# A change to a kernel

A Trainium2 kernel in Tile. Each change is traced through the code before it is run; then its result is given, and at the end why.

## The inputs

From the reference program:

~~~python
D_MODEL = 1024
BATCH = 1
SEQ = 512
DEPTH = 1
DEC_BATCH = 1
DEC_SEQ = 64
PAST_LEN = 1024
CHUNK = 64
D_MIX = D_MODEL
N_HEADS = 8
HEAD_DIM = 64
ATTN_DIM = N_HEADS * HEAD_DIM
IDX_HEADS = 8
IDX_DIM = 64
TOPK_MAX = 256
CONV_DIM = D_MIX - ATTN_DIM
CONV_WIDTH = 31
D_FF = 4 * D_MODEL
Q_BLOCK = CHUNK
EPS = 1e-6
NEG_INF = -1e30
PROJ_SIZES = (ATTN_DIM, ATTN_DIM, ATTN_DIM, IDX_HEADS * IDX_DIM, IDX_DIM, IDX_HEADS, CONV_DIM, CONV_DIM)
PROJ_DIM = int(sum(PROJ_SIZES))
PROJ_SPLITS = tuple(int(v) for v in np.cumsum(PROJ_SIZES)[:-1])
kernel_name = "hybrid_dsa_conformer_stream_step"
_drawn_inputs = setup_inputs
def setup_inputs(seed: int = 0) -> dict:
    key = jax.random.key(seed)
    ks = jax.random.split(key, 24)
    nrm = lambda k, shape, scale: jax.random.normal(k, shape, jnp.float32) * scale
    return {
        "x_prompt": nrm(ks[0], (BATCH, SEQ, D_MODEL), 1.0),
        "x_sample": nrm(ks[1], (DEC_BATCH, DEC_SEQ, D_MODEL), 1.0),
        "c_prompt": nrm(ks[2], (BATCH, D_MODEL), 1.0),
        "c_sample": nrm(ks[3], (DEC_BATCH, D_MODEL), 1.0),
        "cache_k": nrm(ks[4], (DEPTH, DEC_BATCH, PAST_LEN, N_HEADS, HEAD_DIM), 1.0),
        "cache_v": nrm(ks[5], (DEPTH, DEC_BATCH, PAST_LEN, N_HEADS, HEAD_DIM), 1.0),
        "cache_kidx": nrm(ks[6], (DEPTH, DEC_BATCH, PAST_LEN, IDX_DIM), 1.0),
        "state_conv": nrm(ks[7], (DEPTH, DEC_BATCH, CONV_WIDTH - 1, CONV_DIM), 0.5),
        "w_ada": nrm(ks[8], (DEPTH, D_MODEL, 6 * D_MODEL), 0.5 * D_MODEL ** -0.5),
        "b_ada": nrm(ks[9], (DEPTH, 6 * D_MODEL), 0.02),
        "norm1_g": 1.0 + nrm(ks[10], (DEPTH, D_MODEL), 0.02),
        "w_in": nrm(ks[11], (DEPTH, D_MODEL, PROJ_DIM), D_MODEL ** -0.5),
        "conv_w": nrm(ks[12], (DEPTH, CONV_WIDTH, CONV_DIM), CONV_WIDTH ** -0.5),
        "conv_b": nrm(ks[13], (DEPTH, CONV_DIM), 0.02),
        "conv_ln_g": 1.0 + nrm(ks[14], (DEPTH, CONV_DIM), 0.02),
        "conv_ln_b": nrm(ks[15], (DEPTH, CONV_DIM), 0.02),
        "w_out": nrm(ks[16], (DEPTH, D_MIX, D_MODEL), D_MIX ** -0.5),
        "norm2_g": 1.0 + nrm(ks[17], (DEPTH, D_MODEL), 0.02),
        "w_ff1": nrm(ks[18], (DEPTH, D_MODEL, D_FF), D_MODEL ** -0.5),
        "w_ff2": nrm(ks[19], (DEPTH, D_FF, D_MODEL), D_FF ** -0.5),
        "final_g": 1.0 + nrm(ks[20], (D_MODEL,), 0.02),
    }
def setup_inputs(seed=0):
    import zlib
    import numpy as np
    out = dict(_drawn_inputs(seed))
    spreads = {}
    factors = {'cache_k': 3.119,
     'norm1_g': 2.803,
     'conv_b': 8.0,
     'conv_ln_g': 26.945,
     'conv_ln_b': 25.196,
     'norm2_g': 6.245,
     'final_g': 8.379}
    for name, (base, spread) in spreads.items():
        noise = np.random.default_rng([zlib.crc32(name.encode()), seed]).standard_normal(out[name].shape)
        drawn = base * np.exp(spread * noise) if base else spread * noise
        out[name] = __import__('jax').numpy.asarray(drawn.astype(out[name].dtype))
    for name, factor in factors.items():
        out[name] = (out[name] * factor).astype(out[name].dtype)
    return out
~~~

## The kernel

This version passes the check below. Parts that the changes do not touch are left out, as marked.

~~~python
from contextlib import ExitStack
import concourse.bass as bass
import concourse.tile as tile
from concourse import mybir
from concourse._compat import with_exitstack
FT = mybir.dt.float32
FR = mybir.dt.float32r
BF = mybir.dt.bfloat16
I32 = mybir.dt.int32
AF = mybir.ActivationFunctionType
OP = mybir.AluOpType
AX = mybir.AxisListType
D = 1024
NK = 8
SEQ, SAMP = 512, 64
TOK = SEQ + SAMP
HALF = TOK // 2
JS = (slice(0, HALF), slice(HALF, TOK))
LS = (slice(0, 320), slice(320, TOK))
LT = ((0, 128), (128, 128), (256, 64), (320, 128), (448, 128))
SEGS = (((0, HALF, 0),), ((0, SEQ - HALF, 0), (SEQ - HALF, HALF, 1)))
PAST = 1024
KEYS = PAST + SAMP
KH = KEYS // 2
CH = ((0, 512), (512, 1024), (1024, KEYS))
NKEY = (128, 256, 384, 512)
TOPS = 256
FF = 4096
NP_ = 4
KP = FF // 128 // NP_
W = 31
ADA = 10
VEC, PEC = (0, 3), (1, 2)
P = dict(PRW=30, TPE=5, CS0=43, KYW=5, TAP=2, T0=20, IDX=2, TKS=12, ATT=4, SMP=6, MOD=21, CPW=15, MODL=6, S0=4, KEYW=5, TAPW=8, SCW=14, MODW=20, QIW=6, CSW=16, TKW=9, TK2=2, TKP=2, ATW=6, SMW=6, TT=3, CN1=8, CN2=21, CN3=8, RT=3, CNW=17)
HALO = W - 1
UW = HALO + SEQ + HALO + SAMP
CW = UW - HALO
CT = CW // 3
RW = CT + 28
EPS = 1e-6
NEG = -1e30
SENT = -3e38
FMAX = 3.4028234663852886e38
BIG = 1e33
SLOPES = [2.0 ** -(h + 1) for h in range(8)]
C_Q, C_K, C_V, C_QI, C_KI, C_GA, C_GB = 0, 512, 1024, 1536, 2048, 2120, 2632
WI_SCALE = 0.3535533845424652 * 0.125
SH1, SC1, G1, SH2, SC2, G2 = range(6)
R_B, R_G1, R_G2, R_CB, R_LG, R_LB, R_N = 0, 48, 56, 64, 68, 72, 76
A, B, S = slice(0, 64), slice(64, 128), slice(SEQ, TOK)
def f(ap):
    return ap.bitcast(FT)
def pump(g, n):
    for _ in range(n):
        next(g, None)
def chain(*gs):
    for g in gs:
        yield from g
@with_exitstack
def step_kernel(ctx: ExitStack, tc: tile.TileContext, io):
    nc = tc.nc
    act, dve, pool, pe = nc.scalar, nc.vector, nc.gpsimd, nc.tensor
    def new_pool(stack, name, bufs=1):
        return stack.enter_context(tc.tile_pool(name=name, bufs=bufs, reuse_waits="tile"))
    cst = new_pool(ctx, "cst")
    wgt = new_pool(ctx, "wgt", 2)
    med = new_pool(ctx, "med", 8)
    sml = new_pool(ctx, "sml", 8)
    big = new_pool(ctx, "big", 13)
    ps = ctx.enter_context(tc.tile_pool(name="ps", bufs=1, space=bass.MemoryType.PSUM))
    def mt(shape, dt, name, tag="m", bufs=2):
        return med.tile(shape, dt, name=name, tag=tag, bufs=bufs)
    def bank(tag, bufs):
        return ps.tile([128, 512], FT, name="ps_" + tag, tag=tag, bufs=bufs)
    def p_acc():
        return bank("acc", 3)
    def p_lg():
        return bank("lg", 2)
    def p_tp():
        return bank("tp", 2)
    def p_av():
        return bank("av", 1)
    def copy_to(eng, out, in_, scale=None):
        if eng is act:
            act.activation(out, in_, AF.Copy, scale=1.0 if scale is None else scale)
        elif eng is pool:
            pool.tensor_scalar(out, in_, 1.0, 1.0, op0=OP.mult, op1=OP.mult)
        elif scale is None:
            eng.tensor_copy(out, in_)
        else:
            eng.tensor_scalar(out, in_, scale, None, op0=OP.mult)
    def sub(eng, out, a, b):
        eng.tensor_tensor(out, a, b, op=OP.subtract)
    x_p, x_s = io["x_prompt"][0], io["x_sample"][0]
    w_ada, w_in, w_out = io["w_ada"][0], io["w_in"][0], io["w_out"][0]
    w_ff1, w_ff2 = io["w_ff1"][0], io["w_ff2"][0]
    def xtile(i):
        return (x_p[128 * i:128 * i + 128], 128) if i < 4 else (x_s, SAMP)
    start = ExitStack()
    stp = new_pool(start, "start")
    rows = stp.tile([128, 128], FT, name="rows")
    crow = stp.tile([16, 128], FT, name="crow")
# ... lines 103 to 107 left out
    for i in range(5):
        src, n = xtile(i)
        t = stp.tile([128, D], FT, name=f"xtok{i}")
# ... lines 111 to 115 left out
    BLOCKS = ((0, 2), (2, 2), (4, 2), (6, 1), (7, 1))
    def load_block(b):
        f0, nf = BLOCKS[b]
        tiles = []
        for v in range(2):
            for kh in range(2):
                t = stp.tile([128, 4, 256], FT, name="ada", tag="ada", bufs=ADA)[:, :, :128 * nf]
                c0 = 1024 * v + 128 * f0
                nc.sync.dma_start(t, w_ada[512 * kh:512 * kh + 512, c0:c0 + 128 * nf].rearrange("(k p) c -> p k c", p=128))
                tiles.append(t)
        return tiles
    wraw = {}
    def load_w(name, src, r0, c0, n=128):
        raw = wgt.tile([128, NK, 128], FT, name="wraw", tag="wraw", bufs=3)
        nc.sync.dma_start(raw[:, :, :n], src[r0:r0 + 1024, c0:c0 + n].rearrange("(k p) c -> p k c", p=128))
        wraw[name] = (raw, n)
    def split_w(name, hi=None, lo=None, eng=pool):
        raw, n = wraw.pop(name)
        if hi is None:
            hi = wgt.tile([128, NK, 128], FR, name="whi", tag="whi", bufs=2)
            lo = wgt.tile([128, NK, 128], FR, name="wlo", tag="wlo", bufs=2)
        copy_to(act, hi[:, :, :n], raw[:, :, :n])
        sub(eng, lo[:, :, :n], raw[:, :, :n], f(hi[:, :, :n]))
        return hi, lo, n
    small = stp.tile([128, 2, 512], FT, name="small")
# ... lines 141 to 156 left out
    ident = cst.tile([128, 128], FT, name="ident")
    par = cst.tile([128, 128], FT, name="par")
    ones = cst.tile([128, 128], FT, name="ones")
    onec = cst.tile([128, 128], FT, name="onec")
    eps = cst.tile([128, 1], FT, name="eps")
    jp = stp.tile([128, 128], FT, name="jp")
# ... lines 163 to 172 left out
    cs = cst.tile([128, NK, 32], FT, name="cs")
    pool.memset(cs, 0.0)
    cols = cst.tile([128, 128], FT, name="cols")
    def columns():
        t = p_tp()
        pe.transpose(t[:, :16], crow, ident[:16, :16])
        for s in range(2):
            act.activation(cs[:, :, s], t[:, 8 * s:8 * s + 8], AF.Silu)
        t = p_tp()
        pe.transpose(t[:, :R_N], rows[:R_N, :], ident[:R_N, :R_N])
        copy_to(dve, cols[:, :R_N], t[:, :R_N])
    mod = cst.tile([128, 6, 2, 8], FT, name="mod")
    sel = cst.tile([128, 2, 2], FT, name="sel")
    iv = ident.rearrange("p (v h x) -> p v h x", h=2, x=32)
    dve.tensor_tensor(sel, iv[:, :, 0, 0:2], iv[:, :, 1, 0:2], op=OP.add)
    def mod_steps(g, f0, nf, operand):
# ... lines 189 to 200 left out
        for c in range(nf):
            pe.matmul(t[:, 4 * c:4 * c + 4], lhsT=m[:, 128 * c:128 * c + 128], rhs=sel, start=True, stop=True)
        r = slice(f0, f0 + nf)
        src = t[:, :4 * nf].rearrange("p (c v s) -> p v s c", v=2, s=2)
        def both(c0):
            return cols[:, None, c0:c0 + nf].to_broadcast([128, 2, nf])
        for v in range(2):
            dve.tensor_tensor(mod[:, 2 * g + v, :, r], src[:, v], both(R_B + 16 * g + 8 * v + f0), op=OP.add)
        if g != 1:
            o = mod[:, SC1 if g == 0 else SC2, :, r]
            dve.scalar_tensor_tensor(o, o, 1.0, both((R_G1 if g == 0 else R_G2) + f0), op0=OP.add, op1=OP.mult)
    ssq = cst.tile([128, 8], FT, name="ssq")
    hat = stp.tile([128, NK, TOK], FT, name="hat")
    def rms(i):
        t, n = xt[i]
        junk = mt([128, D], BF, "junk")
        r = ssq[:n, i:i + 1]
        act.activation(junk[:n], t[:n], AF.Square, accum_out=r)
        act.activation(r, r, AF.Sqrt, bias=eps[:n], scale=1.0 / D)
        dve.reciprocal(r, r)
        dve.tensor_scalar(t[:n], t[:n], r, None, op0=OP.mult)
    def turn_in(i):
        t, n = xt[i]
        for b in range(2):
            p = p_lg() if b else p_acc()
            for c in range(4):
                k = 4 * b + c
                pe.transpose(p[:, n * c:n * c + n], t[:n, 128 * k:128 * k + 128], ident[:n, :n])
            copy_to(act if b else dve, hat[:, 4 * b:4 * b + 4, 128 * i:128 * i + n],
                    p[:, :4 * n].rearrange("p (k c) -> p k c", k=4))
    hT = []
    def modulate(k):
        h = big.tile([128, 2, TOK], FR, name="h", tag="b")
        full = mt([128, TOK], FT, "hfull")
        for s, r in ((0, slice(0, SEQ)), (1, S)):
            a, b = mod[:, SC1, s, k:k + 1], mod[:, SH1, s, k:k + 1]
            act.activation(h[:, 0, r], hat[:, k, r], AF.Identity, scale=a, bias=b)
            dve.tensor_scalar(full[:, r], hat[:, k, r], a, b, op0=OP.mult, op1=OP.add)
        sub(dve, h[:, 1, :], full, f(h[:, 0, :]))
        hT.append(h)
    def mm3(out, w, src, cs_, first, last):
        hi, lo = w
        pe.matmul(out, lhsT=hi, rhs=src[:, 0, cs_], start=first, stop=False)
        pe.matmul(out, lhsT=hi, rhs=src[:, 1, cs_], start=False, stop=False)
        pe.matmul(out, lhsT=lo, rhs=src[:, 0, cs_], start=False, stop=last)
    behind = [None]
    raws, ready, side, flags = [], [], [], set()
    def w_cols(c0):
        return w_in[:, c0:c0 + 128].rearrange("(k p) c -> p k c", p=128)
    def w_rows(hf, mm):
        return w_out[512 * hf:512 * hf + 512, 256 * mm:256 * mm + 256].rearrange("(k p) c -> p k c", p=128)
    def f_rows(src, r0, c0):
        return src[r0:r0 + 1024, c0:c0 + 128].rearrange("(k p) c -> p k c", p=128)
    order = [w_cols(C_QI + 128 * p) for p in range(4)]
    for c in (1, 2, 3):
        order += [w_cols(C_GB + 128 * c), w_cols(C_GA + 128 * c)]
    for p in range(4):
        order += [w_cols(c0 + 128 * p) for c0 in (C_V, C_K, C_Q)]
    order += [w_rows(hf, mm) for hf in (1, 0) for mm in range(4)]
    for part in range(NP_):
        order += [f_rows(w_ff1, 0, 128 * (KP * part + m)) for m in range(KP)]
        order += [f_rows(w_ff2, 128 * KP * part, 128 * m) for m in range(NK)]
    stay = []
    def fetch():
        if order:
            raw = wgt.tile([128, 1024], FT, name="wraw", tag="wraw", bufs=3)
            src = order.pop(0)
            nc.sync.dma_start(raw.rearrange("p (k c) -> p k c", k=src.shape[1]), src)
            raws.append(raw)
    def split():
        if raws:
            raw = raws.pop(0)
            hi, lo = stay.pop(0)() if len(stay) > len(raws) + len(order) else [
                wgt.tile([128, 1024], FR, name=nm, tag=nm, bufs=2) for nm in ("whi", "wlo")]
            for c in (slice(0, 512), slice(512, 1024)):
                copy_to(act, hi[:, c], raw[:, c])
                behind[0] = pool.tensor_tensor(lo[:, c], raw[:, c], f(hi[:, c]), op=OP.subtract).ins
            ready.append((hi, lo))
    def take():
        fetch()
        w = ready.pop(0)
        split()
        return w
    def spawn(g, wait=1):
        side.append([wait, g])
    def tick():
        for e in list(side):
            e[0] -= 1
            if e[0] <= 0:
                try:
                    e[0] = next(e[1]) or 1
                except StopIteration:
                    side.remove(e)
    def until(cond):
        while not cond():
            tick()
    def mtile(evac):
        hi, lo = take()
        for j in range(2):
            t = p_acc()
            for k in range(NK):
                c = slice(128 * k, 128 * k + 128)
                mm3(t[:, :HALF], (hi[:, c], lo[:, c]), hT[k], JS[j], k == 0, k == NK - 1)
                tick()
            evac(j, t[:, :HALF], JS[j])
    def evac_stack(dst, scale):
        def go(j, p, cs_):
            copy_to(act, dst[A, 0, cs_], p[A], scale)
            copy_to(act, dst[B, 1, cs_], p[B], scale)
            for o, s, hi in ((dst[B, 0, cs_], A, dst[A, 0, cs_]), (dst[A, 1, cs_], B, dst[B, 1, cs_])):
                if scale is None:
                    sub(dve, o, p[s], f(hi))
                else:
                    dve.scalar_tensor_tensor(o, p[s], scale, f(hi), op0=OP.mult, op1=OP.subtract)
        return go
    kiw = mt([128, TOK], FT, "kiw")
    kip = big.tile([128, 2, TOK], FR, name="kip", tag="b")
    def evac_ki(j, p, cs_):
        copy_to(dve, kiw[:72, cs_], p[:72])
        copy_to(act, kip[A, 0, cs_], p[A])
        copy_to(act, kip[B, 0, cs_], p[A])
        sub(dve, kip[A, 1, cs_], p[A], f(kip[A, 0, cs_]))
        sub(dve, kip[B, 1, cs_], p[A], f(kip[A, 0, cs_]))
    banks = []
    fw = {}
    def first_w(m, eng):
        hl = [stp.tile([128, NK, 128], FR, name=f"fw{m}{z}") for z in range(2)]
        fw[m] = split_w(("ki", "gb0", "ga0")[m], *hl, eng=eng)
    def front(b):
        f0, nf = BLOCKS[b]
        g = mod_steps(0, f0, nf, lambda v, kh, kk: ada[b][2 * v + kh][:, kk, :])
        next(g)
        yield
        pump(g, 1)
        for k in range(f0, f0 + nf):
            modulate(k)
            yield
    def products(k, *ms):
        h = hT[k]
        for i in ((0, 1), (2,)):
            for m in ms:
                hi, lo, n = fw[m]
                for j in range(2):
                    t = banks[2 * m + j][:n, :HALF]
                    for z in i:
                        w, x = ((hi, 0), (lo, 0), (hi, 1))[z]
                        pe.matmul(t, lhsT=w[:, k, :n], rhs=h[:, x, JS[j]], start=k + z == 0, stop=k == NK - 1 and z == 2)
    cw = cst.tile([128, 4, W], FT, name="cw")
    us = cst.tile([128, 4, 32], FT, name="us")
    wcol = cst.tile([128, 128], FT, name="wcol")
    i4 = cst.tile([128, 32], FT, name="i4")
# ... lines 352 to 372 left out
    for i in range(5):
# ... lines 374 to 377 left out
        turn_in(i)
    def step(*todo):
        if not banks:
            banks.extend([p_acc(), p_acc(), p_acc(), p_lg(), p_lg(), p_av()])
        for e in todo:
            if isinstance(e, int):
                next(fr[e])
            else:
                products(*e)
# ... lines 387 to 400 left out
    ckr = big.tile([128, 8, 2, 64], FT, name="ckr", tag="b")
# ... lines 402 to 413 left out
    drm = mid.enter_context(tc.tile_pool(name="drm", bufs=1, space=bass.MemoryType.DRAM))
    def dt_(shape, dt, name):
        return mdp.tile(shape, dt, name=name, tag="d", bufs=7)
    def conv_pe(c):
# ... lines 418 to 420 left out
        ud = drm.tile([128, UW + 4], FT, name="ud", tag="ud", bufs=2)
# ... lines 422 to 440 left out
    yc = [mdp.tile([128, CW], FT, name=f"yc{c}") for c in range(4)]
    def glu_evac(c):
        u[c] = mdp.tile([128, UW + 4], FT, name="u", tag="u", bufs=4)
# ... lines 444 to 448 left out
        def evac_gb(j, p, cs_):
            act.activation(sig[:, cs_], p, AF.Sigmoid)
        def evac_ga(j, p, cs_):
            for a, b, s in SEGS[j]:
                o = HALO + HALF * j + a + HALO * s
                dve.tensor_tensor(u[c][:, o:o + b - a], p[:, a:b], sig[:, HALF * j + a:HALF * j + b], op=OP.mult)
        return evac_gb, evac_ga
    def conv_state(c):
        t = p_tp()
        for s, o in enumerate((SEQ, SEQ + HALO + SAMP)):
            pe.transpose(t[:HALO, 128 * s:128 * s + 128], u[c][:, o:o + HALO], ident)
        m = mt([128, 2, 128], FT, "cso")
        copy_to(act, m[:HALO], t[:HALO, :256].rearrange("p (s x) -> p s x", s=2))
        for s, nm in enumerate(("conv_prompt", "conv_sample")):
            nc.sync.dma_start(io[nm][0, 0][:, 128 * c:128 * c + 128], m[:HALO, s])
        yield
    def glu(c):
        evac_gb, evac_ga = glu_evac(c)
        mtile(evac_gb)
        mtile(evac_ga)
        spawn(conv_state(c), P["CSW"])
        flags.add(("glu", c))
    def conv_taps(c):
        for j in range(W):
            src, w = u[c][:, j:j + CW], cw[:, c, j:j + 1]
            if j == 0:
                dve.tensor_scalar(yc[c], src, w, cols[:, R_CB + c:R_CB + c + 1], op0=OP.mult, op1=OP.add)
            else:
                dve.scalar_tensor_tensor(yc[c], src, w, yc[c], op0=OP.mult, op1=OP.add)
            yield
# ... lines 479 to 482 left out
    qi = [big.tile([128, 2, TOK], FR, name="qi", tag="b") for _ in range(4)]
    diag = mdp.tile([128, 12, 128], FR, name="diag")
    kiwt = mdp.tile([128, 5, 72], FT, name="kiwt")
    wsc = mdp.tile([128, 4, 8], FT, name="wsc")
    wss = mdp.tile([128, 4], FT, name="wss")
    kic = [dt_([128, 1024], FR, "kic") for _ in range(2)]
    score = [None] + [mdp.tile([128, 512], FT, name="score", tag="pT", bufs=4)[:, :NKEY[i]] for i in (1, 2, 3)]
    dm = [mdp.tile([128, NKEY[i]], FR, name=f"dm{i}") for i in range(4)]
# ... lines 491 to 514 left out
    def bump():
        qdone[0] += 1
        yield
    def scores():
        qis = dt_([128, 4, 2, SAMP], FR, "qis")
        sacc = dt_([128, KEYS], FT, "sacc")
        sful.append(big.tile([128, KH], FT, name="sful", tag="b"))
# ... lines 522 to 551 left out
        def total():
            for a, b, bank_ in ((0, 512, p_lg), (512, KH, p_tp)):
                t = bank_()
                for s in range(2):
                    pe.matmul(t[64 * s:64 * s + 64, :b - a], lhsT=par[:, :64], rhs=sacc[:, KH * s + a:KH * s + b], start=True,
                              stop=True, tile_position=(0, 64 * s), skip_group_check=True)
                copy_to(act, sful[0][:, a:b], t[:, :b - a])
                yield 2
            spawn(topk_sample(sful[0]), 1)
# ... lines 561 to 573 left out
    def distance(i):
        n = NKEY[i]
        d = mdp.tile([128, 512], FT, name="dist", tag="pr", bufs=2)[:, :n]
        with tc.issue_after(behind[0]):
            pool.iota(d, pattern=[[-1, n]], base=128 * i, channel_multiplier=1, allow_small_or_imprecise_dtypes=True)
        act.activation(d, d, AF.Abs)
        return d
    last = [None]
    def topk_prompt():
        def steps(*ts):
            m8 = [sml.tile([128, 8], FT, name="m8", tag="m8") for _ in ts]
            for m, i in zip(m8, ts):
                dve.max(m, score[i])
            for m, i in zip(m8, ts):
                last[0] = dve.match_replace(score[i], m, score[i], SENT).ins
        def penalty(i):
            n = NKEY[i]
            pen = mt([128, 512], FT, "pen")
            dve.tensor_scalar(pen[:, :n], score[i], SENT, BIG, op0=OP.not_equal, op1=OP.mult)
            last[0] = dve.tensor_tensor(dm[i], pen[:, :n], distance(i), op=OP.add).ins
            flags.add(("dm", i))
# ... lines 595 to 604 left out
    bits = mdp.tile([128, 16, 3], I32, name="bits")
    low = [29, 27, 25, 24] + list(range(22, -1, -2))
    dms = []
    def topk_sample(sful):
        sg = mdp.tile([128, 24], FT, name="sg")
# ... lines 610 to 613 left out
        dms.append(big.tile([128, KEYS], FR, name="dms", tag="b"))
        gc = mdp.tile([128, 2, KH], BF, name="gc", tag="sp", bufs=1)
        eq, cum = gc[:, 0], gc[:, 1].bitcast(mybir.dt.int16)
        def swap(dst, src):
            for o, i in ((A, B), (B, A)):
                dve.tensor_scalar(dst[o], src[i], -1.0, None, op0=OP.mult)
        def count(thr, op):
            dve.tensor_scalar(cum, sful, thr, 0.0, op0=op, op1=OP.add, accum_out=cnt)
            swap(oth, cnt)
            sub(dve, cnt, cnt, oth)
# ... lines 624 to 668 left out
    qbd = mdp.tile([128, 4, 2, 128], FR, name="qbd")
    ksn = mdp.tile([128, 4, 2, SAMP], FR, name="ksn")
    vsn = mdp.tile([SAMP, 512], FT, name="vsn")
    st = {}
    def qkv(p):
# ... lines 674 to 676 left out
        def evac_q(j, t, cs_):
            n = HALF if j == 0 else SEQ - HALF
            r = slice(HALF * j, HALF * j + n)
            for s, (own, oth) in enumerate(((A, B), (B, A))):
                copy_to(act, qd[s][own, 0, r], t[own, :n], 0.125)
                copy_to(act, qd[s][oth, 0, r], t[own, :n], 0.125)
                dve.scalar_tensor_tensor(qd[s][own, 1, r], t[own, :n], 0.125, f(qd[s][own, 0, r]), op0=OP.mult, op1=OP.subtract)
                copy_to(act, qd[s][oth, 1, r], f(qd[s][own, 1, r]))
                if j:
                    o = qbd[own, p, :, 64 * s:64 * s + 64]
                    copy_to(act, o[:, 0], t[own, n:HALF], 0.125)
                    dve.scalar_tensor_tensor(o[:, 1], t[own, n:HALF], 0.125, f(o[:, 0]), op0=OP.mult, op1=OP.subtract)
        def evac_k(j, t, cs_):
            n = HALF if j == 0 else SEQ - HALF
            r = slice(HALF * j, HALF * j + n)
            copy_to(act, kst[A, 0, r], t[A, :n])
            copy_to(act, kst[B, 1, r], t[B, :n])
            sub(dve, kst[B, 0, r], t[A, :n], f(kst[A, 0, r]))
            sub(dve, kst[A, 1, r], t[B, :n], f(kst[B, 1, r]))
            if j:
                copy_to(act, ksn[:, p, 0], t[:, n:HALF])
                sub(dve, ksn[:, p, 1], t[:, n:HALF], f(ksn[:, p, 0]))
            copy_to(act, kv[:, 0, cs_], t)
        def evac_v(j, t, cs_):
            copy_to(act, kv[:, 1, cs_], t)
        def tokens(z):
# ... lines 703 to 705 left out
            m = mdp.tile([128, 4, 128], FT, name="kvtok", tag="kv", bufs=2) if z else mt([128, 4, 128], FT, "ktok")
# ... lines 707 to 729 left out
    def attn_prompt(p):
# ... lines 731 to 734 left out
        mixT[p] = big.tile([128, 2, TOK], FR, name="mix", tag="b")
        units = [(i, s) for i in range(4) for s in range(2)]
        prob, probT = {}, {}
        def logits(x):
# ... lines 739 to 744 left out
            prob[x] = pt = mdp.tile([128, 512], FT, name="prob", tag="pr", bufs=2)
            m = sml.tile([128, 4], FT, name="mx", tag="mx")
# ... lines 747 to 750 left out
        def turn(x):
            i, s = units[x]
            pt, t = prob.pop(x), p_tp()
            for c in range(i + 1):
                pe.transpose(t[:, 128 * c:128 * c + 128], pt[:, 128 * c:128 * c + 128], ident)
            probT[x] = mdp.tile([128, 512], FT, name="probT", tag="pT", bufs=4)
            copy_to(act, probT[x][:, :NKEY[i]], t[:, :NKEY[i]])
        def values(i):
            av = p_av()
            pts = [probT.pop(2 * i + s) for s in range(2)]
            for c in range(i + 1):
                for s in range(2):
                    pe.matmul(av[64 * s:64 * s + 64, :128], lhsT=vt[:, c, 64 * s:64 * s + 64],
                              rhs=pts[s][:, 128 * c:128 * c + 128], start=c == 0, stop=c == i, tile_position=(0, 64 * s),
                              skip_group_check=True)
            r = slice(128 * i, 128 * i + 128)
            copy_to(act, mixT[p][:, 0, r], av[:, :128])
            sub(dve, mixT[p][:, 1, r], av[:, :128], f(mixT[p][:, 0, r]))
# ... lines 769 to 779 left out
    def attn_sample(p):
        def load(nm, c):
            t = mdp.tile([128, 4, 128], FT, name="ct", tag="ct", bufs=2)
            src = io[nm][0, 0].rearrange("(i p) h d -> p i (h d)", p=128)
            nc.sync.dma_start(t, src[:, 4 * c:4 * c + 4, 128 * p:128 * p + 128])
            return t
# ... lines 786 to 789 left out
        pt = mdp.tile([128, KEYS], FT, name="sprob", tag="sp", bufs=1)
        m = sml.tile([128, 8], FT, name="mx", tag="mx")
        kk = {2: ksn[:, p]}
        def kturn(c):
            t = p_tp()
            for i in range(4):
                pe.transpose(t[:, 128 * i:128 * i + 128], ck[c][:, i], ident)
            kk[c] = mdp.tile([128, 2, 512], FR, name="kT", tag="kT", bufs=1)
            copy_to(act, kk[c][:, 0], t)
            sub(dve, kk[c][:, 1], t, f(kk[c][:, 0]))
        def logits(c):
            a, b = CH[c]
            n = b - a
            t = p_lg()
            k = kk.pop(c)
            for x, (ql, kl) in enumerate(((0, 0), (0, 1), (1, 0))):
                pe.matmul(t[:, :n], lhsT=qbd[:, p, ql], rhs=k[:, kl], start=x == 0, stop=False)
            pe.matmul(t[:, :n], lhsT=diag[:, 8 + p, :], rhs=dms[0][:, a:b], start=False, stop=True)
            copy_to(act, pt[:, a:b], t[:, :n])
            dve.tensor_reduce(m[:, c:c + 1], t[:, :n], axis=AX.X, op=OP.max)
# ... lines 810 to 818 left out
        act.activation(pt, pt, AF.Exp, bias=m[:, 3:4], accum_out=m[:, 4:5])
# ... lines 820 to 823 left out
        for b, (a, e) in enumerate(CH):
# ... lines 825 to 829 left out
            pT = mdp.tile([128, 512], FT, name="sprobT", tag="pT", bufs=4)
# ... lines 831 to 844 left out
    def mod_rest():
        def load(g, fb):
            tl = []
            for v in range(2):
                t = mdp.tile([128, NK, 128], FT, name="ada2", tag="ada2", bufs=2)
                c0 = 2048 * g + 1024 * v + 128 * fb
                nc.sync.dma_start(t, w_ada[:, c0:c0 + 128].rearrange("(k p) c -> p k c", p=128))
                tl.append(t)
            return tl
        todo = [(g, fb) for g in (1, 2) for fb in range(8)]
# ... lines 855 to 862 left out
    def spread(acc, scale, dst, dg):
        t = p_tp()
        pe.matmul(t[:, 0:5], lhsT=ones, rhs=ones[:, 0:5], start=True, stop=True)
        for i in range(5):
            n = 128 if i < 4 else SAMP
            pe.matmul(t[:n, i:i + 1], lhsT=acc[:, 128 * i:128 * i + n], rhs=ones[:, 0:1], start=True, stop=True)
        r = sml.tile([128, 8], FT, name="rs", tag="rs", bufs=2)[:, :5]
        act.activation(r, t[:, :5], AF.Sqrt, bias=eps, scale=scale)
        dve.reciprocal(r, r)
        dgv = dg.rearrange("p (i c) -> p i c", i=5)
        dve.tensor_tensor(dgv, ident[:, None, :].to_broadcast([128, 5, 128]), r[:, :, None].to_broadcast([128, 5, 128]), op=OP.mult)
        yield P["CN3"]
        ta, tb = p_tp(), p_tp()
        pe.matmul(ta, lhsT=ones, rhs=dg[:, :SEQ], start=True, stop=True)
        pe.matmul(tb[:, :SAMP], lhsT=ones, rhs=dg[:, SEQ:TOK], start=True, stop=True)
        copy_to(act, dst[:, :SEQ], ta)
        copy_to(act, dst[:, S], tb[:, :SAMP])
        yield
    mixC = []
    def conv_norm():
        while "taps" not in flags:
            yield
        sm = mdp.tile([128, UW + 4], FT, name="csum", tag="u", bufs=4)
# ... lines 886 to 889 left out
        YR = ((0, SEQ, 0), (SEQ, TOK, SEQ + HALO))
# ... lines 891 to 893 left out
        s2 = mdp.tile([128, UW + 4], FT, name="csq", tag="u", bufs=4)
# ... lines 895 to 908 left out
    def mix_conv():
        for c in range(4):
            m = big.tile([128, 2, TOK], FR, name="mixc", tag="b")
            copy_to(act, m[:, 0], yc[c][:, :TOK])
            sub(dve, m[:, 1], yc[c][:, :TOK], f(m[:, 0]))
            mixC.append(m)
    x1 = []
    def residual_in():
        for _ in range(4):
            x1.append(big.tile([128, 2, TOK], FT, name="x1", tag="b"))
        todo = [(b, i) for b in range(2) for i in range(5)]
        xs = []
        def load():
            if todo:
                b, i = todo.pop(0)
                src, n = xtile(i)
                t = dt_([128, 512], FT, "xre")
                nc.sync.dma_start(t[:n], src[:, 512 * b:512 * b + 512])
                xs.append((t, n))
# ... lines 928 to 941 left out
    def residual(t, r, m, g):
        xm = x1[m // 2][:, m % 2]
        for s, a, b in ((0, r.start, min(r.stop, SEQ)), (1, max(r.start, SEQ), r.stop)):
            if a < b:
                dve.scalar_tensor_tensor(xm[:, a:b], t[:, a - r.start:b - r.start], mod[:, g, s, m:m + 1], xm[:, a:b],
                                         op0=OP.mult, op1=OP.add)
    def out_half(src, done):
        late = []
        for mm in range(4):
# ... lines 951 to 965 left out
    def prepare():
# ... lines 967 to 977 left out
        for p in range(4):
            for s in range(2):
                r = slice(64 * s, 64 * s + 64)
                pool.tensor_scalar(diag[r, 8 + p, :], ident[r], -SLOPES[2 * p + s], 1.0, op0=OP.mult, op1=OP.mult)
        yield
    def samples():
        for p in range(4):
            yield from attn_sample(p)
    def convs_pe():
        for c in PEC:
            while "scores" not in flags or ("glu", c) not in flags:
                yield
            yield 8
            yield from conv_pe(c)
    def convs():
        taps = [conv_taps(c) for c in range(4)]
        yield P["S0"]
        for _ in range(P["T0"]):
            next(taps[0])
            yield P["TPE"]
        while "prompt" not in flags:
            yield
        for c in VEC:
            for _ in range(W - P["T0"] if c == 0 else W):
                with tc.issue_after(last[0]):
                    next(taps[c])
                yield P["TAP"]
        flags.add("taps")
    with tc.manual_schedule(engines={mybir.EngineType.PE}):
# ... lines 1007 to 1023 left out
        for p in range(4):
            qkv(p)
        until(lambda: "norm" in flags)
        mix_conv()
        spawn(residual_in())
        out_half(mixC, lambda m, j: None)
        until(lambda: not side)
    mid.close()
    late = ctx.enter_context(ExitStack())
    ffp = new_pool(late, "ff")
    def ft_(shape, dt, name):
        return ffp.tile(shape, dt, name=name, tag="d", bufs=21)
    mlp = ExitStack()
    mlp.enter_context(tc.manual_schedule(engines={mybir.EngineType.PE, mybir.EngineType.Activation, mybir.EngineType.DVE,
                                                  mybir.EngineType.Pool}))
    act.activation(ssq[:, 7:8], eps, AF.Sqrt)
    s2 = ft_([128, TOK], FT, "s2x")
    h2 = [ft_([128, 2, TOK + 2], FR, "h2") for _ in range(NK)]
    for m, h in enumerate(h2):
        copy_to(act, h[:, 0, TOK:], mod[:, SH2, :, m])
    for m, h in enumerate(h2):
        sub(dve, h[:, 1, TOK:], mod[:, SH2, :, m], f(h[:, 0, TOK:]))
    owed = []
    def settle():
        while owed:
            owed.pop(0)()
    def norm2(m, j):
        xm, h, r = x1[m // 2][:, m % 2], h2[m], JS[j]
        settle()
        q = p_tp()[:, :HALF]
        segs = [(slice(HALF * j + o, HALF * j + e), mod[:, SC2, s, m:m + 1]) for o, e, s in SEGS[j]]
        for c, a in segs:
            act.activation(h[:, 0, c], xm[:, c], AF.Copy, scale=a)
        act.activation(q, xm[:, r], AF.Square)
        def rest():
            for c, a in segs:
                dve.scalar_tensor_tensor(h[:, 1, c], xm[:, c], a, f(h[:, 0, c]), op0=OP.mult, op1=OP.subtract)
            if m == 0:
                copy_to(dve, s2[:, r], q)
            else:
                dve.tensor_tensor(s2[:, r], q, s2[:, r], op=OP.add)
        owed.append(rest)
    out_half(mixT, norm2)
    settle()
    rbc = ft_([128, TOK], FT, "rbc")
    dg = ft_([128, 640], FT, "dg2")
    turns = [0]
    def p_ff():
        turns[0] += 1
        return (p_av, p_lg, p_lg, p_acc, p_acc, p_acc)[turns[0] % 6]()
    def weight():
        return [w.rearrange("p (k c) -> p k c", k=NK) for w in take()]
    def group(t, w, src, r, ks):
        for k in ks:
            mm3(t, (w[0][:, k], w[1][:, k]), src[k], r, k == 0, k == NK - 1)
    FRONT, LAST = range(NK - 1), range(NK - 1, NK)
    JX = (slice(0, HALF), slice(HALF, TOK + 2))
    def ff1(ts, parts=(range(NK),)):
        w = weight()
        for ks in parts:
            for j in (1, 0):
                if j not in ts:
                    ts[j] = p_ff()[:, :HALF + 2 * j]
                group(ts[j], w, h2, JX[j], ks)
            yield
    def ff1_evac(ts):
        a = ft_([128, 2, TOK], FR, "a")
        z = mt([128, TOK], FT, "z")
        bs = sml.tile([128, 2], FT, name="bs", tag="bs")
        copy_to(dve, bs, ts[1][:, HALF:HALF + 2])
        def half(j):
            r, q = JS[j], ts[j][:, :HALF]
            dve.tensor_tensor(z[:, r], q, rbc[:, r], op=OP.mult)
            settle()
            for o, e, s in SEGS[j]:
                y = z[:, HALF * j + o:HALF * j + e]
                act.activation(y, y, AF.Relu, bias=bs[:, s:s + 1])
            act.activation(q, z[:, r], AF.Square)
            def rest():
                copy_to(dve, a[:, 0, r], q)
                sub(dve, a[:, 1, r], q, f(a[:, 0, r]))
            owed.append(rest)
        half(1)
        half(0)
        return a
    def first_layer(part):
        a_ = []
        if part == 0:
            t0, t1 = {}, {}
            g = ff1(t0, (FRONT, LAST))
            scales = spread(s2, 1.0 / D, rbc, dg)
            next(g)
            pump(scales, 1)
            pump(g, 2)
            pump(ff1(t1), 2)
            pump(scales, 2)
            a_ += [ff1_evac(t0), ff1_evac(t1)]
        while len(a_) < KP:
            t = {}
            pump(ff1(t), 2)
            a_.append(ff1_evac(t))
        settle()
        return a_
    def second_layer(ws, ms, a_, rs):
        gs = [(m, r, p_ff()[:, :r.stop - r.start]) for m in ms for r in rs]
        for m, r, t in gs:
            group(t, ws[m], a_, r, FRONT)
        for m, r, t in gs:
            group(t, ws[m], a_, r, LAST)
            residual(t, r, m, G2)
    for part in range(NP_ - 1):
        a_ = first_layer(part)
        for m in range(NK):
            ws = {m: weight()}
            if m == 0:
                second_layer(ws, (m,), a_, JS[::-1])
            else:
                for r in JS:
                    t = p_ff()[:, :HALF]
                    group(t, ws[m], a_, r, range(NK))
                    residual(t, r, m, G2)
    def kept(m):
        if m < 4:
            return [big.tile([128, 1024], FR, name="wl", tag="b") for _ in range(2)]
        return [ft_([128, 1024], FR, "wl") for _ in range(2)]
    stay += [lambda m=m: kept(m) for m in range(NK)]
    a_ = first_layer(NP_ - 1)
    fg = ft_([128, D], FT, "fg")
    g = io["final_g"]
    nc.sync.dma_start(fg, bass.AP(tensor=g.tensor, offset=g.offset, ap=[[0, 128], [1, D]]))
    fs = cst.tile([128, 5, 8], FT, name="fs")
    def final(i, o, n, ks, y, p):
        t = p()
        w = 128 * len(ks)
        for c, k in enumerate(ks):
            pe.transpose(t[:n, 128 * c:128 * c + 128], x1[k // 2][:, k % 2, o:o + n], ident)
        r = slice(128 * ks[0], 128 * ks[0] + w)
        dve.tensor_tensor(y[:n, r], t[:n, :w], fg[:n, r], op=OP.mult)
        junk = mt([128, 512], FT, "junk2")
        act.activation(junk[:n, :w], t[:n, :w], AF.Square, accum_out=fs[:n, i, ks[0] // 2:ks[0] // 2 + 1])
    def finish(i0, i1, ys):
        n = LT[i0][1]
        v = fs[:n, i0:i1]
        dve.tensor_reduce(v[:, :, 4:5], v[:, :, :4], axis=AX.X, op=OP.add)
        act.activation(v[:, :, 5:6], v[:, :, 4:5], AF.Sqrt, bias=eps[:n], scale=1.0 / D)
        dve.reciprocal(v[:, :, 6:7], v[:, :, 5:6])
        for i, y in zip(range(i0, i1), ys):
            o = LT[i][0]
            dve.tensor_scalar(y[:n, :512], y[:n, :512], fs[:n, i, 6:7], None, op0=OP.mult)
            act.activation(y[:n, 512:], y[:n, 512:], AF.Copy, scale=fs[:n, i, 6:7])
            for c in (slice(0, 512), slice(512, D)):
                if o < SEQ:
                    nc.sync.dma_start(io["y_prompt"][0, o:min(o + n, SEQ), c], y[:min(n, SEQ - o), c])
                if o + n > SEQ:
                    nc.sync.dma_start(io["y_sample"][0, :, c], y[SEQ - o:n, c])
    pool.memset(fs, 0.0)
    ws = [weight(), weight()]
    second_layer(ws, (0, 1), a_, LS[:1])
    for m in range(2, NK):
        ws.append(weight())
        t = p_ff()[:, :320]
        group(t, ws[m], a_, LS[0], range(NK))
        residual(t, LS[0], m, G2)
    ys = [big.tile([128, D], FT, name="y", tag="b") for _ in range(2)]
    for m in range(NK):
        t = p_ff()[:, :TOK - 320]
        group(t, ws[m], a_, LS[1], range(NK))
        residual(t, LS[1], m, G2)
        if m < 3:
            o, n = LT[m]
            y = ft_([128, D], FT, "y")
            final(m, o, n, (0, 1, 2, 3), y, p_lg)
            final(m, o, n, (4, 5, 6, 7), y, p_tp)
            finish(m, m + 1, (y,))
        for ks in ((0, 1, 2, 3), (4, 5, 6), (7,)):
            if ks[-1] == m:
                for i, p in ((3, p_lg), (4, p_tp)):
                    final(i, *LT[i], ks, ys[i - 3], p)
    finish(3, 5, ys)
    mlp.close()
_INS = ["x_prompt", "x_sample", "c_prompt", "c_sample", "cache_k", "cache_v", "cache_kidx", "state_conv", "w_ada",
        "b_ada", "norm1_g", "w_in", "conv_w", "conv_b", "conv_ln_g", "conv_ln_b", "w_out", "norm2_g", "w_ff1",
        "w_ff2", "final_g"]
_OUTS = [("y_prompt", (1, 512, 1024)), ("y_sample", (1, 64, 1024)), ("k_prompt", (1, 1, 512, 8, 64)),
# ... lines 1208 to 1210 left out
def kernel(**inputs):
# ... lines 1212 to 1216 left out
    for name in _INS:
# ... lines 1218 to 1221 left out
        io[name] = nc.dram_tensor(name, a.shape, mybir.dt.from_np(a.dtype), kind="ExternalInput").ap()
    for name, shape in _OUTS:
        io[name] = nc.dram_tensor(name, shape, FT, kind="ExternalOutput").ap()
    with tile.TileContext(nc) as tc:
        step_kernel(tc, io)
    r = run_bass_kernel_spmd(nc, [arrays], core_ids=[0])
    return tuple(r.results[0][name] for name, _ in _OUTS)
~~~

## The check

Each version is built for the chip and then run in the instruction-level simulator with its race detector on. The run must end, and the outputs must be finite and agree with the reference within bounds. A version can fail by a data race, a semaphore race, a deadlock, NaN or inf, wrong values, a read of memory that it has not written, or a refusal by the build. The simulator fills memory that was never written with NaN and refuses most reads of bytes that still belong to an earlier tile. Tile gives a tile its slot at its first write; tiles of one tag take their slots in the order in which the code first writes them, while other ready work may be reordered; a deadlock over slots is found when the kernel is built.

## Change 1, to the kernel above

~~~diff
--- before.py
+++ after.py
@@ -261,9 +261,9 @@
         order += [f_rows(w_ff1, 0, 128 * (KP * part + m)) for m in range(KP)]
         order += [f_rows(w_ff2, 128 * KP * part, 128 * m) for m in range(NK)]
     stay = []
-    def fetch():
+    def fetch(home=None):
         if order:
-            raw = wgt.tile([128, 1024], FT, name="wraw", tag="wraw", bufs=3)
+            raw = home() if home else wgt.tile([128, 1024], FT, name="wraw", tag="wraw", bufs=3)
             src = order.pop(0)
             nc.sync.dma_start(raw.rearrange("p (k c) -> p k c", k=src.shape[1]), src)
             raws.append(raw)
@@ -1032,7 +1032,7 @@
     late = ctx.enter_context(ExitStack())
     ffp = new_pool(late, "ff")
     def ft_(shape, dt, name):
-        return ffp.tile(shape, dt, name=name, tag="d", bufs=21)
+        return ffp.tile(shape, dt, name=name, tag="d", bufs=23)
     mlp = ExitStack()
     mlp.enter_context(tc.manual_schedule(engines={mybir.EngineType.PE, mybir.EngineType.Activation, mybir.EngineType.DVE,
                                                   mybir.EngineType.Pool}))
@@ -1106,22 +1106,161 @@
         half(1)
         half(0)
         return a
-    def first_layer(part):
-        a_ = []
-        if part == 0:
-            t0, t1 = {}, {}
-            g = ff1(t0, (FRONT, LAST))
-            scales = spread(s2, 1.0 / D, rbc, dg)
-            next(g)
-            pump(scales, 1)
-            pump(g, 2)
-            pump(ff1(t1), 2)
-            pump(scales, 2)
-            a_ += [ff1_evac(t0), ff1_evac(t1)]
+    full = [None] * 4
+    OPS = ("11", "12", "22", "s1", "s2", "s3", "s4")
+    ops = {}
+    def normalize(i):
+        full[i] = ft_([128, 2, TOK], FT, "full")
+        for z in range(2):
+            m, y = i + 4 * z, full[i][:, z]
+            dve.tensor_tensor(y, x1[m // 2][:, m % 2], rbc, op=OP.mult)
+            for r, s in ((slice(0, SEQ), 0), (S, 1)):
+                act.activation(y[:, r], y[:, r], AF.Identity, scale=mod[:, SC2, s, m:m + 1], bias=mod[:, SH2, s, m:m + 1])
+    def operands():
+        for n, o in enumerate(OPS):
+            ops[o] = [big.tile([128, 2, TOK], FR, name="op", tag="b") if 2 * n + e < 9 else ft_([128, 2, TOK], FR, "op")
+                      for e in range(2)]
+        for i in range(4):
+            a11, a21 = full[i][:, 0, JS[0]], full[i][:, 0, JS[1]]
+            a12, a22 = full[i][:, 1, JS[0]], full[i][:, 1, JS[1]]
+            t = ft_([128, 4, HALF], FT, "sums")
+            c = slice(HALF * (i % 2), HALF * (i % 2) + HALF)
+            def put(o, src):
+                x = ops[o][i // 2]
+                copy_to(act, x[:, 0, c], src)
+                sub(dve, x[:, 1, c], src, f(x[:, 0, c]))
+            dve.tensor_tensor(t[:, 0], a21, a22, op=OP.add)
+            sub(dve, a21, a11, a21)
+            sub(dve, t[:, 1], t[:, 0], a11)
+            sub(dve, t[:, 2], a12, t[:, 1])
+            yield
+            put("11", a11)
+            put("12", a12)
+            yield
+            put("22", a22)
+            put("s3", a21)
+            yield
+            put("s1", t[:, 0])
+            put("s2", t[:, 1])
+            put("s4", t[:, 2])
+            yield
+    pairs, blocks = {}, {}
+    def sums(q, n):
+        if n == 0:
+            pairs[q] = raws.pop(0), raws.pop(0), ft_([128, 2, 512], FT, "wsum")
+        b0, b1, t = pairs[q]
+        b11, b21, b12, b22 = b0[:, :512], b0[:, 512:], b1[:, :512], b1[:, 512:]
+        out, x, y = ((t[:, 0], b12, b11), (t[:, 1], b22, t[:, 0]), (b12, b22, b12), (b21, b21, t[:, 1]))[n]
+        sub(dve, out, x, y)
+    def block(g):
+        q, b = g // 7, g % 7
+        b0, b1, t = pairs[q]
+        src = (b0[:, :512], t[:, 1], b0[:, 512:], b1[:, :512], t[:, 0], b0[:, 512:], b1[:, 512:])[b]
+        nm = ("whi", "wlo")[g % 2]
+        w = blocks[g] = wgt.tile([128, 1024], FR, name=nm, tag=nm, bufs=2).rearrange("p (z c) -> p z c", z=2)
+        copy_to(act, w[:, 0], src)
+        return lambda eng: sub(eng, w[:, 1], src, f(w[:, 0]))
+    MOVING = ("11", "s2", "12", "s3", "s1", "22", "s4")
+    def early(n):
+        if n == 0:
+            sums(0, 0)
+            sums(0, 1)
+            for g in range(2):
+                block(g)(dve)
+        else:
+            sums(0, 2)
+    def made(q, a, r):
+        act.activation(q, q, AF.Relu)
+        act.activation(q, q, AF.Square)
+        copy_to(act, a[:, 0, r], q)
+        owed.append(lambda: sub(dve, a[:, 1, r], q, f(a[:, 0, r])))
+    def fast_layer():
+        a_ = [None] * KP
+        end = 7 * (KP // 2)
+        for g in range(end + 1):
+            q, s = g // 7, g % 7
+            if g < end:
+                if s in (0, 1, 4):
+                    bank_ = p_ff()[:, :HALF]
+                    if s == 0:
+                        old, bk = (bk if q else None), {}
+                    bk["abxxc"[s]] = bank_
+                t = bk["ababcbc"[s]]
+                w, x = blocks.pop(g), ops[MOVING[s]]
+                for k in range(4):
+                    c = slice(128 * k, 128 * k + 128)
+                    r = slice(HALF * (k % 2), HALF * (k % 2) + HALF)
+                    for n, (z, y) in enumerate(((0, 0), (0, 1), (1, 0))):
+                        pe.matmul(t, lhsT=w[:, z, c], rhs=x[k // 2][:, y, r], start=s in (0, 1, 4) and k + n == 0,
+                                  stop=k == 3 and n == 2, skip_group_check=True)
+            todo = [block(h) for h in ((2, 3) if g == 0 else (g + 3,)) if h < end]
+            settle()
+            if s == 0 and g:
+                dve.tensor_tensor(old["c"], old["c"], old["u2"], op=OP.add)
+                made(old["c"], a_[2 * q - 1], JS[0])
+            if g == end:
+                break
+            if s == 1:
+                bk["y"] = ffp.tile([128, 2, HALF], FT, name="y3", tag="y3", bufs=1)
+                copy_to(act, bk["y"][:, 0], bk["a"])
+                sums(q, 3)
+            if s == 2:
+                bk["u2"] = ffp.tile([128, HALF], FT, name="u2", tag="u2", bufs=1)
+                dve.tensor_tensor(bk["u2"], bk["b"], bk["y"][:, 0], op=OP.add)
+            if s == 3:
+                a_[2 * q] = ft_([128, 2, TOK], FR, "a")
+                made(bk["a"], a_[2 * q], JS[0])
+            if s == 4:
+                dve.tensor_tensor(bk["y"][:, 1], bk["b"], bk["y"][:, 0], op=OP.add)
+            if s == 5:
+                a_[2 * q + 1] = ft_([128, 2, TOK], FR, "a")
+                bk["d"] = p_ff()[:, :HALF]
+                dve.tensor_tensor(bk["d"], bk["c"], bk["y"][:, 1], op=OP.add)
+                made(bk["d"], a_[2 * q + 1], JS[1])
+            if s == 6:
+                dve.tensor_tensor(bk["b"], bk["b"], bk["y"][:, 0], op=OP.add)
+                made(bk["b"], a_[2 * q], JS[1])
+            for w in todo:
+                w(dve if s in (0, 2, 5) and w is todo[0] else pool)
+            if q + 1 < KP // 2 and s in (3, 4, 6):
+                sums(q + 1, {3: 0, 4: 1, 6: 2}[s])
+            if s == 4:
+                fetch()
+                if q < KP // 2 - 2:
+                    fetch(spare)
+            if q == KP // 2 - 1 and s == 5:
+                split()
+        settle()
+        return a_
+    def spare():
+        return ft_([128, 1024], FT, "wraw2")
+    def weight2(m):
+        if m < NK - 2:
+            return weight()
+        fetch()
+        fetch(spare)
+        w = ready.pop(0)
+        if m == NK - 2:
+            split()
+        else:
+            early(0)
+        return [v.rearrange("p (k c) -> p k c", k=NK) for v in w]
+    def first_layer():
+        t0, t1 = {}, {}
+        g = ff1(t0, (FRONT, LAST))
+        scales = spread(s2, 1.0 / D, rbc, dg)
+        next(g)
+        pump(scales, 1)
+        pump(g, 2)
+        pump(ff1(t1), 2)
+        pump(scales, 2)
+        a_ = [ff1_evac(t0), ff1_evac(t1)]
         while len(a_) < KP:
             t = {}
             pump(ff1(t), 2)
             a_.append(ff1_evac(t))
+            if len(a_) in (4, 5, 6, 7):
+                normalize(len(a_) - 4)
         settle()
         return a_
     def second_layer(ws, ms, a_, rs):
@@ -1132,22 +1271,28 @@
             group(t, ws[m], a_, r, LAST)
             residual(t, r, m, G2)
     for part in range(NP_ - 1):
-        a_ = first_layer(part)
+        a_ = fast_layer() if part else first_layer()
+        prep = iter(()) if part else operands()
         for m in range(NK):
-            ws = {m: weight()}
+            ws = {m: weight2(m)}
             if m == 0:
                 second_layer(ws, (m,), a_, JS[::-1])
+                pump(prep, 1)
             else:
                 for r in JS:
                     t = p_ff()[:, :HALF]
                     group(t, ws[m], a_, r, range(NK))
                     residual(t, r, m, G2)
+                    pump(prep, 1)
+                    if m == NK - 1 and r is JS[0]:
+                        early(1)
+        pump(prep, 1)
     def kept(m):
-        if m < 4:
+        if m >= 4:
             return [big.tile([128, 1024], FR, name="wl", tag="b") for _ in range(2)]
         return [ft_([128, 1024], FR, "wl") for _ in range(2)]
     stay += [lambda m=m: kept(m) for m in range(NK)]
-    a_ = first_layer(NP_ - 1)
+    a_ = fast_layer()
     fg = ft_([128, D], FT, "fg")
     g = io["final_g"]
     nc.sync.dma_start(fg, bass.AP(tensor=g.tensor, offset=g.offset, ap=[[0, 128], [1, D]]))
@@ -1184,7 +1329,7 @@
         t = p_ff()[:, :320]
         group(t, ws[m], a_, LS[0], range(NK))
         residual(t, LS[0], m, G2)
-    ys = [big.tile([128, D], FT, name="y", tag="b") for _ in range(2)]
+    ys = [ft_([128, D], FT, "y") for _ in range(2)]
     for m in range(NK):
         t = p_ff()[:, :TOK - 320]
         group(t, ws[m], a_, LS[1], range(NK))
~~~

### Trace

1. Hunks in order.
   - `fetch(home=None)` can place a raw weight outside tag wraw.
   - Tag "d" of pool ff grows from 21 to 23 slots.
   - New are `normalize`, `operands`, `sums`, `block`, `early`, `made`, `fast_layer`, `spare`, `weight2` and a `first_layer` for part 0 only. They touch tags d, b, whi/wlo and wraw, the new tags y3 and u2 (one slot each), and the banks of `p_ff`.
   - The part loop calls `fast_layer` for parts 1 and 2 and pumps `operands`. The last part calls `fast_layer` too.
   - `kept` puts m>=4 in "b" and the rest in "d". `ys` moves to "d".

2. Algebra. With b11, b21 from raw 2q and b12, b22 from raw 2q+1, `sums` gives T1=b12-b11, T2=b22-T1, then b12 becomes T3=b22-b12, and b21 becomes b21-T2, which is -T4. `operands` gives S1=a21+a22, a21 becomes S3=a11-a21, S2=S1-a11, S4=a12-S2. The blocks (B11, T2, B21, T3, T1, -T4, B22) meet MOVING (11, s2, 12, s3, s1, 22, s4). Bank a collects P1+P2=C11. The copy of a at s=1 is taken before P2, so y0=P1. u2=P6+P1=U2, y1=P6+P7+P1=U3, d=P5+U3=C22, b+y0=C21, c+u2=C12. This is Winograd's form, provided each bank dictionary belongs to its own pair.

3. PSUM bits. `start` is set only on the first matmul of s=0, 1, 4. The Trainium skill's PSUM page says that a matmul without first_mm adds where the bit is set, and that VectorE and ScalarE writes leave the bits alone. Banks a, b, c each get one start, and a later product adds. Each two-input vector instruction has at most one PSUM input, as c with u2, c with y1, b with y0. Pool receives only raw, wsum and w, all SBUF. No operand is illegal.

4. Do block sources have the right contents? Block 2 (B21) is made at g=0 and its low half is subtracted in the same trip. `sums(q, 3)` overwrites b21 at s=1. Block 5 is made at g=2, after that. T3 for pair 0 comes from `early(1)` before g=0 makes block 3. For pair 1, sums come at g=3, 4, 6; blocks 7, 8, 10 at g=4, 5, 7. Each source precedes its block. Closed.

5. Weight stream. The initial queue lengths lie in unprinted lines; one ready and one raw fit the 2 and 3 slots. At m=6, `fetch(); fetch(spare)` and a split leave raws f0, f1. m=7 adds f2, f3 and pops f0, f1. In the layer, q=0 s=3 pops f2, f3 and s=4 adds f4, f5; q=1 pops f4, f5 and adds f6, f7; q=2 pops f6, f7 and adds g0; q=3 adds g1 and splits g0. The end is one ready and one raw again. In the last part, 8 > 1+6 makes g0 use `kept(0)`. whi/wlo: block g+3 reuses the slot of block g-1, whose matmuls are already emitted. Closed.

6. Slots of the large tags. "b": four x1 tiles plus nine ops tiles make 13 of 13; later x1 plus eight kept tiles make 12. "d": at the end of part 0's first layer, h2 8, rbc 1, a 8, full 4 make 21 of 23. At the tail, a 8, kept 8, fg 1, ys 2, y 3 make 22. `operands` has 16 yields, and the pumps are 1+14+1=16. Closed.

7. Space in bytes per partition. cst printed tiles come to 5888, wgt 7*4096=28672, med 2*2304=4608, sml about 832, big 13*4608=59904: 99904. ff: 4624 pads to 4640, times 23 is 106720, plus y3 2304 and u2 1152: 110176. The sum is 210080 against about 208 KiB. It fits unless left-out tiles add more than about 2,750 bytes.

8. `p_ff` rotation. A pair takes four banks in order a, b, c, d. d of pair q takes the slot of b of pair q-1, whose last read was settled at s=0. c of pair q takes the slot of a of pair q-1. No cycle among in-pair accesses.

9. One-slot tags, run by hand. u2 of pair q is first written at s=2 by `dve.tensor_tensor(bk["u2"], bk["b"], bk["y"][:, 0], op=OP.add)`. It is read in `dve.tensor_tensor(old["c"], old["c"], old["u2"], op=OP.add)` at the next s=0. For q=0: written at g=2, read at g=7; u2 of q=1 is written at g=9. The read comes first. q=1: written at g=9, read at g=14, next write at g=16. q=2: written at g=16, read at g=21, next write at g=23. These three are in order.

10. Last trip: g=28, q=4, s=0. Which dictionary is `old`? It is assigned only by `old, bk = (bk if q else None), {}`, which stands inside `if g < end:`. With end=28 that block is skipped. The last assignment ran at g=21, where `old` became the dictionary of pair 2 and `bk` the new one of pair 3. So at g=28 the addition runs on c and u2 of pair 2 again, and `made(old["c"], a_[2 * q - 1], JS[0])` puts that into a_[7]. The c and u2 of pair 3 are never combined.

11. What does that late access do to the slot? u2 has bufs=1. The tile of pair 2 now has an accessor at g=28, and its release depends on all accessors. The tile of pair 3 is first written by VectorE at g=23 and needs that slot. The late read is also a VectorE instruction, and `manual_schedule` lists DVE, so VectorE keeps program order: the g=23 write stands before the g=28 read. The write waits for a release that waits for the read, which stands behind the write. No other engine can break this cycle.

12. y3, the other one-slot tag: y of pair 3 is written at g=22, and the last read of y of pair 2 is at g=20 (s=6). Nothing at g=28 reads y. Closed. The old c bank is not reallocated inside pair 3 (in part 1 it has tag lg, and pair 3 takes tags acc and av), so the bank adds no second cycle.

13. Weighing. The first finding met is the slot cycle on u2, present already in part 1's `fast_layer` and certain on every schedule because VectorE's order is fixed. Were it absent, a_[7] of each fast layer would hold wrong numbers for the first 288 tokens, but that needs a run. Space is the lesser risk. The forecast is a deadlock over the u2 slot, reported when the kernel is built.

Verdict before the run: it deadlocks (chance of passing: 3 in 100).

### Result

The version deadlocked.

~~~text
DeadlockException: Deadlock detected!
Tile wraw_7371 (needed by I-7372, InstDMACopy from kernel.py::268) is waiting for a slot of tag 'wraw' (without tag= or offset=, a tile's tag is its name) of pool 'wgt' (bufs=3); all of that tag's slots are held by wraw_7042, wraw_7186, wraw_7322.
Tile u2_7285 (needed by I-7286, InstTensorTensor from kernel.py::1209) is waiting for a slot of tag 'u2' (without tag= or offset=, a tile's tag is its name) of pool 'ff' (bufs=1); all of that tag's slots are held by u2_7143.
If the tiles on a line above must be live at the same time, raise bufs= for their tag or give some of them another tag.
  line 1370, in kernel: with tile.TileContext(nc) as tc:
~~~

## Trying a fix

Steps 10 and 11 found this fault. In the message, u2_7285 is the tile of pair 3, blocked by u2_7143 of pair 2. The blocked VectorE stream also keeps a raw weight in use, so wraw_7371 waits. `old` and `bk` must also rotate at g=28.

~~~diff
--- before.py
+++ after.py
@@ -1180,9 +1180,9 @@
         for g in range(end + 1):
             q, s = g // 7, g % 7
+            if s == 0:
+                old, bk = (bk if q else None), {}
             if g < end:
                 if s in (0, 1, 4):
                     bank_ = p_ff()[:, :HALF]
-                    if s == 0:
-                        old, bk = (bk if q else None), {}
                     bk["abxxc"[s]] = bank_
                 t = bk["ababcbc"[s]]
~~~

At g=28 `old` becomes the dictionary of pair 3, so u2 of pair 2 is last read at g=21, before the write at g=23, and a_[7] gets its own sum. The wraw wait should clear with it, because block 26 releases its raw weight at g=23. No tile or byte is added. The risk left is a hidden fault: the space total near its limit, tag d at 22 of 23, or rounding in the fast products. These weigh less than the closed cycle. Chance of passing: 80 in 100.

The patched version passed the check.

The pass confirms that carrying `bk` over on every s=0 trip, the last included, cures the fault, and that the wraw wait goes with it. The code shows how the blocked VectorE stream kept the raw weight in use: of the last reads of that weight, the copy and the subtraction of block 26, the copy runs on ScalarE and the subtraction on VectorE at g=23, behind the u2 write; the message names only the slots. The final sum now uses pair 3. No wait is added, and no overlap or part of the change is given up; the printed code shows no other place with this slip. The patched version was not run on a chip, and the pass does not measure the margins in space or rounding.

## Why change 1 failed

The deciding rule is that a one-slot tag passes to its next tile only after the last access to the previous one, and that an engine in `manual_schedule` keeps the code's order; the code and the message bear this out. Before the change, the layer had no drain trip and no one-slot tag in ff: each `ff1_evac` call used its own banks and tiles, and its work carried between rounds was the closures in `owed`, each bound to the tiles of its own call.

On a chip. The build stops while the instructions are being ordered, so no program exists and nothing reaches a chip.

The trace in hindsight. The forecast was right, and by the real cause, which steps 10 and 11 found. Step 9 calls pair 2's u2 in order, which holds only for its read at g=21; its second read at g=28, found in steps 10 and 11, comes after the next write. The recount agrees: write at g=23 and late read at g=28, 16 yields against 16 pumps, 210080 bytes in the printed tiles with about 2,750 left.

The wrong a_[7] of step 13 never showed, because the build stopped first; in the patched version `old` is pair 3's dictionary there. The patched version keeps 23 slots of "d" and the tags y3 and u2, so its pass also settles the space doubt of step 7: the left-out tiles fit. Steps 5 and 7 rested partly on left-out lines, and the pass showed no fault in either.

To carry over. When a loop gets an extra drain trip for work carried over from the previous round, check that the carried reference is also advanced on that trip. A stale one adds a late access to an old tile. If a newer tile needs that tile's slot and is first written earlier in the order of an engine kept in program order, and the tag has no other slot free, the build deadlocks. With slots to spare, the same slip would combine the wrong round's data.
